# A change to a kernel

A Trainium2 kernel in raw Bass. Each change is traced through the code before it is run; then its result is given, and at the end why.

## The inputs

From the reference program:

~~~python
D_MODEL = 1024
BATCH = 1
SEQ = 128
DEPTH = 1
DEC_BATCH = 1
DEC_SEQ = 128
PAST_LEN = 128
GRID_W = 64
N_HEADS = 8
HEAD_K = D_MODEL // N_HEADS
HEAD_V = D_MODEL // N_HEADS
HGRN_K = N_HEADS * HEAD_K
HGRN_V = N_HEADS * HEAD_V
CHUNK = 16
CONV_DIM = D_MODEL // 2
CONV_WIDTH = 31
N_EXPERTS = 64
N_GROUPS = 8
TOPK_GROUPS = 4
TOP_K = 8
EXPERT_FF = 256
SHARED_FF = 256
ROUTED_SCALE = 2.5
N_MOD = 6
EPS = 1e-6
IN_COLS = 3 * HGRN_K + 2 * HGRN_V + 2 * CONV_DIM + 2 * D_MODEL
kernel_name = 'hybrid_hgrn2_conformer_moe_prefix_diffusion'
_drawn_inputs = setup_inputs
def setup_inputs(seed: int = 0) -> dict:
    key = jax.random.key(seed)
    ks = jax.random.split(key, 32)
    def nrm(k, shape, scale):
        return jax.random.normal(k, shape, jnp.float32) * scale
    d = D_MODEL
    return {
        'x_prompt': nrm(ks[0], (BATCH, SEQ, d), 1.0),
        'x_sample': nrm(ks[1], (DEC_BATCH, DEC_SEQ, d), 1.0),
        'state_hgrn': nrm(ks[2], (DEC_BATCH, DEPTH, 2, N_HEADS, HEAD_K, HEAD_V), 0.3),
        'c': nrm(ks[3], (DEC_BATCH, d), 1.0),
        'c_ctx': nrm(ks[4], (d,), 1.0),
        'w_ada': nrm(ks[5], (DEPTH, d, N_MOD * d), 0.5 * d ** -0.5),
        'b_ada': nrm(ks[6], (DEPTH, N_MOD * d), 0.02),
        'norm1_g': 1.0 + nrm(ks[7], (DEPTH, d), 0.02),
        'w_in': nrm(ks[8], (DEPTH, d, IN_COLS), d ** -0.5),
        'hgrn_lb_logits': nrm(ks[9], (DEPTH, 2, HGRN_K), 0.5),
        'hgrn_norm_g': 1.0 + nrm(ks[10], (DEPTH, HGRN_V), 0.02),
        'w_proj_hgrn': nrm(ks[11], (DEPTH, HGRN_V, d), HGRN_V ** -0.5),
        'conv_dw_w': nrm(ks[12], (DEPTH, CONV_WIDTH, CONV_DIM), CONV_WIDTH ** -0.5),
        'conv_dw_b': nrm(ks[13], (DEPTH, CONV_DIM), 0.02),
        'conv_norm_g': 1.0 + nrm(ks[14], (DEPTH, CONV_DIM), 0.02),
        'conv_norm_b': nrm(ks[15], (DEPTH, CONV_DIM), 0.02),
        'w_proj_conv': nrm(ks[16], (DEPTH, CONV_DIM, d), CONV_DIM ** -0.5),
        'w_out': nrm(ks[17], (DEPTH, d, d), d ** -0.5),
        'norm2_g': 1.0 + nrm(ks[18], (DEPTH, d), 0.02),
        'w_router': nrm(ks[19], (DEPTH, d, N_EXPERTS), d ** -0.5),
        'router_bias': nrm(ks[20], (DEPTH, N_EXPERTS), 0.01),
        'w_expert_gate_up': nrm(ks[21], (DEPTH, N_EXPERTS, d, 2 * EXPERT_FF), d ** -0.5),
        'w_expert_down': nrm(ks[22], (DEPTH, N_EXPERTS, EXPERT_FF, d), EXPERT_FF ** -0.5),
        'w_shared_gate_up': nrm(ks[23], (DEPTH, d, 2 * SHARED_FF), d ** -0.5),
        'w_shared_down': nrm(ks[24], (DEPTH, SHARED_FF, d), SHARED_FF ** -0.5),
        'final_norm_g': 1.0 + nrm(ks[25], (d,), 0.02),
    }
def setup_inputs(seed=0):
    import zlib
    import numpy as np
    out = dict(_drawn_inputs(seed))
    spreads = {}
    factors = {'state_hgrn': 8.0,
     'norm1_g': 2.875,
     'hgrn_norm_g': 6.231,
     'conv_dw_b': 19.177,
     'conv_norm_g': 29.614,
     'conv_norm_b': 37.912,
     'final_norm_g': 7.965,
     'norm2_g': 4.464,
     'router_bias': 3.184}
    for name, (base, spread) in spreads.items():
        noise = np.random.default_rng([zlib.crc32(name.encode()), seed]).standard_normal(out[name].shape)
        drawn = base * np.exp(spread * noise) if base else spread * noise
        out[name] = jnp.asarray(drawn.astype(out[name].dtype))
    for name, factor in factors.items():
        out[name] = (out[name] * factor).astype(out[name].dtype)
    return out
~~~

## The kernel

This version passes the check below. Parts that the changes do not touch are left out, as marked.

~~~python
from contextlib import ExitStack
import concourse.bass as bass
from concourse import mybir
from concourse.alu_op_type import AluOpType as ALU
ACT = mybir.ActivationFunctionType
F32 = mybir.dt.float32
F32R = mybir.dt.float32r
I32 = mybir.dt.int32
U32 = mybir.dt.uint32
AX = mybir.AxisListType.X
P = 128
D = 1024
KD = D // P
NS = 2
T = NS * P
# ... lines 16 to 20 left out
EPS = 1e-6
CW = 31
CC = 4
# ... lines 24 to 61 left out
PLACES = [-16, -8, 152, 160, 168, 112, 120, 88, 16, 24, 80, 144, 32, 40, 48, 0, 8, 72, 56, 96]
EXTRA_PLACES = 12
FINAL_PLACES = (17, 18, 19)
# ... lines 65 to 77 stand in the diff
X_ALL = X_RANK + NR
R_C, R_BADA, R_G1, R_G2, R_HG, R_LB = 0, 16, 64, 72, 80, 88
R_DWB, R_CNG, R_CNB = 104, 108, 112
R_ALL = 116
# ... lines 82 to 88 left out
        self.eng, self.sem, self.n = eng, sem, 0
# ... lines 90 to 93 left out
    def wait(self, n=None):
# ... lines 95 to 98 left out
def build(nc, A, outs):
    y_prompt, y_sample, new_state = outs
    ctx = ExitStack()
    with ctx:
# ... lines 103 to 128 left out
        x_gained = at("x_gained", 152, [P, KD, T])
# ... lines 130 to 138 left out
        consts = at("consts", 189, [P, C_ALL])
        vec = at("vec", 194.5, [P, P])
        small = at("small", 195, [P, 256])
        ones = at("ones", 196, [P, P])
        dw = at("dw", 196.5, [P, CW, CC])
# ... lines 144 to 187 left out
        bank = [pb(f"bank{i}") for i in range(8)]
# ... lines 189 to 192 left out
        gain1 = sm(16, 16)
# ... lines 194 to 196 left out
        csig = sm(80, 16)
        ssq = sm(96, 2)
# ... lines 199 to 203 left out
        mhalf = sm(136, 16)
# ... lines 205 to 207 left out
        b_col = small[0:NE, 166:168]
        u1_bias = sm(168, 8)
        ssqf_h = sm(186, 4)
        ssqf = sm(156, 2)
# ... lines 212 to 218 stand in the diff
        s_init = sem("init_done")
        own_dve, own_act = sem("own_dve"), sem("own_act")
        lb_done, s_u1_rest = sem("lower_bounds_done"), sem("u1_second_half_loaded")
        ssq_ready, rms_ready = sem("ssq_ready"), sem("rms_ready")
        s_pad, part_ready, part_copied = sem("pad_zeroed"), sem("ada_partial"), sem("ada_partial_copied")
        c_sig, c_silu = sem("c_sig"), sem("c_silu")
        xn_done = sem("xn_done")
        mod_ready, mod_done = sem("mod_ready"), sem("mod_done")
        proj_ready = sem("proj_ready")
        act_evac, dve_evac = sem("act_evac"), sem("dve_evac")
# ... lines 229 to 234 left out
        conv_done, mean_ready, cen_done, csq_done = map(sem, ("conv_done", "mean_ready", "centred", "conv_squared"))
        cvar_ready, cms_done, crms_done, cdiag_done = map(sem, ("cvar_ready", "cms_done", "crms_done", "cdiag_done"))
        cb_ready, cn_done, cs_done, cact_done = map(sem, ("conv_bcast_ready", "conv_normed", "conv_sig", "conv_act"))
# ... lines 238 to 240 left out
        o_hi_done, o_lo_done, m_hi_done, m_lo_done = map(sem, ("o_hi_done", "o_lo_done", "merged_hi_done", "merged_lo_done"))
# ... lines 242 to 246 left out
        b_ready, b_copied = map(sem, ("router_shift_ready", "router_shift_copied"))
        lg_done, inv_rms2_done, diag_inv_done = sem("logits_done"), sem("inverse_rms_done"), sem("inverse_rms_diag_done")
        h_hi_done = sem("h2_hi_done")
        sg_ready, sg_done, su_ready, act_s_done = map(sem, ("shared_gate_ready", "shared_silu_done", "shared_up_ready", "shared_act_done"))
# ... lines 251 to 257 left out
        cnt_ready, nx_done, end_ready, oh_done = map(sem, ("count_ready", "nx_done", "end_ready", "onehot_done"))
# ... lines 259 to 262 left out
        built, ga_ready, ga_evac, gbk_ready, gbk_evac = map(sem, ("built", "gather_a", "gather_a_evac", "gather_b", "gather_b_evac"))
# ... lines 264 to 267 left out
        y_done, x2_done, sqf_done, f_ssq, f_rms, out_done, s_out = map(sem, ("y_done", "x2_done", "x2_squared", "final_ssq", "final_rms", "out_done", "stored"))
# ... lines 269 to 313 left out
        def tile_of(name):
            src = blocks[number[name]][1]
# ... lines 316 to 327 left out
            eng.wait_ge(s_chunk[extra_place(b, part, item)], i * 16 + 16 * (LOADS_BEFORE_EXTRAS + 1 - NIT))
        def gu_tile(place):
            return chunk[place][:, :].rearrange("p (k f) -> p k f", k=4)
# ... lines 331 to 336 stand in the diff
                               ("og0", 2, "dve"), ("og1", 2, "dve"), ("ga0", 2, "act"), ("ga1", 2, "act"), ("gb0", 2, "act"),
# ... lines 338 to 343 stand in the diff
                else:
                    n_dve += 1
                    fills.append((name, j, dve_evac, n_dve))
        fill_no = {(name, j): n for n, (name, j, _, _) in enumerate(fills)}
        def fill_bank(name, j=0):
            return bank[fill_no[name, j] % 4]
        def released(eng, name):
            if name in split[:apart]:
                eng.wait_ge(w_lo_done, 4 * split.index(name) + 4)
            elif name[:3] == "ada":
                eng.wait_ge(part_ready, ADA.index(int(name[3:])) + 1)
            elif name == "u1":
                eng.wait_ge(u1_part_ready, 1)
            else:
                last = {"pc": ("pc3", 0)}.get(name, (name, 1))
                eng.wait_ge(proj_ready, fill_no[last] + 1)
        def evacuated(eng, name, j=0):
            eng.wait_ge(fills[fill_no[name, j]][2], fills[fill_no[name, j]][3])
        def filled(eng, name, j=0):
            eng.wait_ge(proj_ready, fill_no[name, j] + 1)
# ... lines 364 to 424 left out
        def _(sp):
            def load_block(name):
# ... lines 427 to 429 left out
                ks = slice(0, 4 if name == "u1" else tile_of(name).shape[1])
                sp.dma_start(tile_of(name)[:, ks, :], dict(blocks)[name][:, ks, :]).then_inc(s_w[place[name]], 16)
            def load_part(number, part, e):
                src = dn_src[e] if part == 2 else gu_src[e][:, 4 * part:4 * part + 4, :]
                dst = (dn_tile if part == 2 else gu_tile)(place_of(number))
                sp.dma_start(dst, src).then_inc(s_chunk[place_of(number)], 16)
# ... lines 436 to 438 left out
            for s, x in enumerate((A["x_prompt"], A["x_sample"])):
                sp.dma_start(x_tok[:, s, :], x[0]).then_inc(s_x, 16)
            for name, _ in blocks[:-2]:
                load_block(name)
# ... lines 443 to 449 stand in the diff
                        load_fixed(number)
            filled(sp, "gb1", 1)
            sp.dma_start(s0[:, :, :], A["state_hgrn"][0, 0].rearrange("a h k v -> k (a h) v")).then_inc(s_s0, 16)
            sp.wait_ge(g2_evac, 1)
            sp.dma_start(A["mod_rows"], mod_cols[:, :]).then_inc(s_g2_kept, 16)
            released(sp, "pc")
            sp.dma_start(w_r[:, :, :], A["w_router"][0].rearrange("(k p) e -> p k e", p=P)).then_inc(s_wr, 16)
            sp.dma_start(consts_x[:, :], A["consts_x"]).then_inc(s_wr, 16)
# ... lines 458 to 462 left out
            for number in range(EARLY_CHUNKS, 3 * FIXED):
                if number == 5:
                    sp.wait_ge(o_ready, 4)
                    sp.wait_ge(s_g2_kept, 16)
                    for s in range(NS):
                        sp.dma_start(shift_row[:, s, :].rearrange("p (k c) -> p k c", k=KD), mod_row(0, s)).then_inc(s_s0, 16)
# ... lines 469 to 492 left out
            def load_ranked(place, part, e):
                if part == 2:
                    src, dst = dn_src[bass.ds(e, 1)].rearrange("a p c d -> (a p) c d"), dn_tile(place)
                else:
                    src, dst = gu_src[bass.ds(e, 1)][:, :, 4 * part:4 * part + 4, :].rearrange("a p k f -> (a p) k f"), gu_tile(place)
                sp.dma_start(dst, src).then_inc(s_chunk[place], 16)
            sp.wait_ge(order_done, 1)
            for step in range(FIXED_STEPS, NSTEPS):
                if step == SHARED_STEP:
                    for half in range(2):
                        number = CHUNK_NO["shared gate and up", half]
                        freed(number - NCHUNK)
                        sp.dma_start(gu_tile(place_of(number)), cols(A["w_shared_gate_up"][0], 0)[:, 4 * half:4 * half + 4, :]).then_inc(s_chunk[place_of(number)], 16)
                if step == SHARED_DOWN:
                    number = CHUNK_NO["shared down"]
                    freed(number - NCHUNK)
                    sp.dma_start(dn_tile(place_of(number)), A["w_shared_down"][0].rearrange("(c p) d -> p c d", p=P)).then_inc(s_chunk[place_of(number)], 16)
                experts = []
                for part in range(3):
                    for item in range(ITEMS_OF[step]):
# ... lines 513 to 526 left out
                        for c, loaded_half in enumerate((s_chunk[place_of(number)], s_last_half)):
                            src = dn_src[bass.ds(experts[item], 1)][:, :, c:c + 1, :].rearrange("a p c d -> (a p) c d")
# ... lines 529 to 533 left out
            sp.dma_start(x1_back[:, :, :].rearrange("p k t -> p (k t)"), A["x1"]).then_inc(s_x1_back, 16)
            sp.dma_start(fin_g[:, :], A["final_norm_g"].rearrange("(a d) -> a d", a=1).broadcast_to([P, D])).then_inc(s_x, 16)
# ... lines 536 to 557 left out
        def _(pool):
# ... lines 559 to 562 left out
            nc.gpsimd.memset(mhalf, -0.5).then_inc(s_init, 1)
            nc.gpsimd.memset(ones[:, :], 1.0).then_inc(s_init, 1)
            nc.gpsimd.memset(upad[:, :, :, :], 0.0).then_inc(s_init, 1)
            pool.wait_ge(s_init, 3)
            pool.wait_ge(ssq_ready, 1)
            rsqrt(rms, ssq, 2).then_inc(rms_ready, 1)
            for half in range(2):
                pool.wait_ge(fk_done, 16 + 17 * half)
                c = slice(half * 4 * T, (half * 4 + 4) * T)
                nc.gpsimd.tensor_tensor(k_sum[:, c], qk[:, 2, c], qk[:, 3, c], ALU.add).then_inc(fk_done, 1)
# ... lines 573 to 577 left out
            for j in (1, 2):
# ... lines 579 to 582 left out
                nc.gpsimd.tensor_tensor(sq_sum[:, :], first, tmp[:, j % 2, :], ALU.add).then_inc(sq_summed, 1)
# ... lines 584 to 587 left out
                rsqrt(rmsf[:, s:s + 1], ssqf[:, s:s + 1], 1).then_inc(f_rms, 1)
        @block.scalar
        def _(act):
# ... lines 591 to 606 stand in the diff
                                     ACT.Copy).then_inc(act_evac, 1)
            copy_partials(0)
            act.wait_ge(s_init, 3)
            for j in (1, 3):
                act.wait_ge(gain1_done, j + 1)
                filled(act, f"h{j}")
                for kk in range(2):
                    for s in range(NS):
# ... lines 615 to 621 stand in the diff
                loaded(act, split[n])
                for q in quarters:
                    if n not in (0, apart + 1):
                        if split[n - 1][0] == "v" and q < 2:
                            act.wait_ge(w_used, used_by[n - 1] + 1)
                        elif split[n - 1][0] == "v":
                            filled(act, split[n - 1], 1)
                        elif q % 2:
                            filled(act, split[n - 1], q // 2)
                        else:
                            act.wait_ge(w_used, used_by[n - 1] + 1 + q // 2)
                    nc.scalar.activation(part_hi(n, q), tile_of(split[n])[:, :, q * P:(q + 1) * P], ACT.Copy).then_inc(w_hi_done, 1)
            def evacuate_u1(j):
                filled(act, "u1", j)
                for c in range(2):
# ... lines 637 to 650 stand in the diff
            nc.scalar.activation(u1_part[:, :], bank[6][:, :], ACT.Copy).then_inc(u1_part_ready, 1)
            evacuate_u1(1)
            split_hi(0, (2, 3))
            filled(act, "u2", 0)
            split_hi(1, (0, 1))
            act.wait_ge(mod_ready, 3)
            for j in range(2):
                filled(act, "u2", j)
                nc.scalar.activation(tmp[:, j, :], fill_bank("u2", j)[:, :], ACT.Sigmoid).then_inc(act_evac, 1)
# ... lines 660 to 663 left out
            for half in range(2):
                for j in range(2):
                    filled(act, f"q{half}", j)
                    nc.scalar.activation(heads(qk[:, 1, :], half, j), fill_bank(f"q{half}", j)[:, :], ACT.Copy).then_inc(act_evac, 1)
                    split_hi(split.index(f"q{half}") + 1, (2 * j, 2 * j + 1))
                for d, z in enumerate(("zf", "zb")):
                    for j in range(2):
                        filled(act, f"{z}{half}", j)
                        src = fill_bank(f"{z}{half}", j)[:, :]
                        nc.scalar.activation(heads(fg[:, d, :], half, j), src, ACT.Sigmoid)
                        nc.scalar.activation(heads(qk[:, 2 + d, :], half, j), src, ACT.Sigmoid, scale=-1.0).then_inc(act_evac, 1)
# ... lines 675 to 678 left out
                        for hh in range(2):
# ... lines 680 to 682 left out
                            nc.scalar.activation(fg[:, d, c], fg[:, d, c], ACT.Identity, scale=oml[:, i:i + 1], bias=lb[:, i:i + 1]).then_inc(fk_done, 1)
                            nc.scalar.activation(qk[:, 2 + d, c], qk[:, 2 + d, c], ACT.Copy, scale=oml[:, i:i + 1]).then_inc(fk_done, 1)
            def mix_keys(level):
# ... lines 686 to 692 left out
                nc.scalar.activation(dst[:, :, 1, :], halves(qk[:, 3, :], level)[:, :, 1, :], ACT.Copy).then_inc(mix_done, 1)
# ... lines 694 to 696 left out
            for half in range(2):
                for s in range(NS):
                    filled(act, f"v{half}", s)
                    nc.scalar.activation(v_tok[:, s, half * 512:(half + 1) * 512], fill_bank(f"v{half}", s)[:, :], ACT.Copy).then_inc(act_evac, 1)
# ... lines 701 to 705 left out
            act.wait_ge(cen_done, CC)
            nc.scalar.activation(upad_row[:, 0:CC * T], conv[:, :, :].rearrange("p c t -> p (c t)"), ACT.Square).then_inc(csq_done, 1)
# ... lines 708 to 802 left out
            act.dma_start(A["x1"], x_t[:, :, :].rearrange("p k t -> p (k t)")).then_inc(s_x1_kept, 16)
            act.wait_ge(lg_done, 1)
            nc.scalar.activation(score.rearrange("p s e -> p (s e)"), logits, ACT.Sigmoid).then_inc(lg_sig, 1)
            act.wait_ge(inv_rms2_done, 1)
            for s in range(NS):
                nc.scalar.activation(diag_inv[:, s * P:(s + 1) * P], ident, ACT.Copy, scale=inv_rms2[:, s:s + 1]).then_inc(diag_inv_done, 1)
            for j in range(4):
                filled(act, "hr", j)
                s, hf = j // 2, j % 2
                src = fill_bank("hr", j)[:, :].rearrange("t (k p) -> t k p", k=KD)
                ps = slice(64 * hf, 64 * hf + 64)
                nc.scalar.activation(h_hi[:, s, :, ps], src, ACT.Copy, scale=rms2[:, s:s + 1]).then_inc(h_hi_done, 1)
            def gathered(part, n, src=bank[0]):
                act.wait_ge(ga_ready, n)
                nc.scalar.activation(xg[:, 2 * part:2 * part + 2, :].rearrange("p k n -> p (k n)"), src[:, :], ACT.Copy).then_inc(ga_evac, 1)
# ... lines 818 to 820 left out
            def gate(b, n):
# ... lines 822 to 824 left out
                nc.scalar.activation(act_t[:, :, :].rearrange("p c n -> p (c n)"), bank[2 + b][:, 0:2 * P], ACT.Copy).then_inc(t_evac, 1)
# ... lines 826 to 828 left out
            def result_hi(b, n, y_hi=y_hi):
                for h in range(2):
                    act.wait_ge(dn_done, n * 2 + (h + 1))
                    nc.scalar.activation(y_hi[h][:, :], bank[(3 - b, 2 + b)[h]][:, :], ACT.Copy).then_inc(hi_ready, 1)
            for n in range(NSTEPS):
# ... lines 834 to 840 left out
                if n == 0:
                    act.wait_ge(spread2, 1)
                    nc.scalar.activation(inv2[:, :], bank[7][:, 0:T], ACT.Copy).then_inc(inv2_done, 1)
# ... lines 844 to 852 left out
            def final_squares():
                for s in range(NS):
                    for hf in range(2):
# ... lines 856 to 858 left out
                        nc.scalar.activation(fin_sq[:, s, c], fin[:, s, c], ACT.Square, scale=1.0 / 32, accum_out=ssqf_h[:, j:j + 1]).then_inc(sqf_done, 1)
            extras(act, n_extra, lambda: gathered_next(NIT - 1), extra_pair, final_squares)
        @block.vector
# ... lines 862 to 868 stand in the diff
                            vec[:, R_C:R_C + 16].rearrange("p (s k) -> p s k", s=NS), ALU.mult).then_inc(c_silu, 1)
            own.step(V.tensor_tensor(oml, vec[:, R_LB:R_LB + 16], vec[:, R_LB:R_LB + 16], ALU.subtract))
# ... lines 871 to 878 stand in the diff
            def modulation(j0, j1, ready, n):
                dve.wait_ge(mod_ready, ready)
                at_ = ada_sums_at[ready - 1]
                sums = bank[7][:, at_:at_ + 2 * (j1 - j0)].rearrange("p (c i s) -> p s i c", c=4, s=NS)
                for s in range(NS):
                    last = V.tensor_tensor(mod_v[:, j0:j1, s].rearrange("p (i c) -> p i c", c=4), sums[:, s],
                                           vec[:, R_BADA + j0:R_BADA + j1].rearrange("p (i c) -> p i c", c=4), ALU.add)
                    last.then_inc(mod_done, 1)
                dve.wait_ge(mod_done, n)
            def gains(dst, scale, gain):
                g = dst.rearrange("p (k s) -> p k s", s=NS)
                for s in range(NS):
                    own.step(V.scalar_tensor_tensor(g[:, :, s], mod_v[:, scale:scale + 8, s], 1.0, vec[:, gain:gain + 8], ALU.add, ALU.mult))
# ... lines 892 to 895 left out
            for j in (0, 2):
                modulation(8 + 2 * j, 12 + 2 * j, 1 + j // 2, 2 + j)
                for s in range(NS):
                    V.scalar_tensor_tensor(gain1.rearrange("p (k s) -> p k s", s=NS)[:, 2 * j:2 * j + 4, s], mod_v[:, M_SC1 + 2 * j:M_SC1 + 2 * j + 4, s], 1.0,
                                           vec[:, R_G1 + 2 * j:R_G1 + 2 * j + 4], ALU.add, ALU.mult).then_inc(gain1_done, 1)
                dve.wait_ge(gain1_done, 2 + j)
                filled(dve, f"h{j}")
                for kk in range(2):
                    for s in range(NS):
# ... lines 905 to 911 stand in the diff
            evacuated(dve, "h3")
            for k in range(KD):
                dve.wait_ge(h1_hi_done, k + 1)
                for s in range(NS):
# ... lines 916 to 922 stand in the diff
                split_lo(1, (2 * j, 2 * j + 1))
                if j == 0:
                    dve.wait_ge(u1_bias_ready, 1)
# ... lines 926 to 928 left out
                for c in range(2):
                    for s in range(NS):
                        uu = upad[:, 2 * j + c, s, PAD:PAD + P]
                        b = 2 * (2 * j + c) + s
# ... lines 933 to 938 stand in the diff
            for w in range(CW):
                if w in before_tap:
                    split_lo(*before_tap[w])
                for c in range(CC):
                    dst = conv[:, c, :].rearrange("p (s t) -> p s t", s=NS)
                    src = upad[:, c, :, w:w + P]
                    tap = dw[:, w, c:c + 1]
                    if w == 0:
                        ins = V.tensor_scalar(dst, src, tap, vec[:, R_DWB + c:R_DWB + c + 1], ALU.mult, ALU.add)
                    else:
                        own.wait(marks[CC * (w - 1) + c])
                        ins = V.scalar_tensor_tensor(dst, src, tap, dst, ALU.mult, ALU.add)
                    if w < CW - 1:
# ... lines 952 to 954 left out
                if w == CW - 4:
                    split_lo(apart, (0, 1))
# ... lines 957 to 963 stand in the diff
                    dve.wait_ge(sc_ready, n + 1)
                    src = bank[4 + n % 2][:, :].rearrange("p (a t) -> p a t", a=4)
                    dst = att[:, 4 * g:4 * g + 4, :]
                    if level < 0:
                        V.copy_predicated(dst, ident.unsqueeze(1).broadcast_to([P, 4, P]).bitcast(U32), src).then_inc(sc_used, 1)
                    else:
                        V.copy_predicated(dst, mask_of[level].bitcast(U32), src).then_inc(sc_used, 1)
# ... lines 971 to 979 left out
            for c in range(CC):
                V.scalar_tensor_tensor(conv[:, c, :], bank[6][:, 0:T], -1.0 / (CC * P), conv[:, c, :], ALU.mult, ALU.add).then_inc(cen_done, 1)
            def og_gate(half):
                for j in range(2):
# ... lines 984 to 989 left out
                    ins.then_inc(dve_evac, 1)
# ... lines 991 to 1098 left out
            for j in range(4):
# ... lines 1100 to 1102 left out
                for kk in range(2):
# ... lines 1104 to 1110 left out
                    for s in range(NS):
                        k = 2 * j + kk
                        dst = x_t[:, k, s * P:(s + 1) * P]
                        src = bank[4][:, s * P:(s + 1) * P] if k == KD - 1 else fill_bank(*key)[:, kk * T + s * P:kk * T + (s + 1) * P]
# ... lines 1115 to 1170 left out
            def h_rest(j):
                dve.wait_ge(h_hi_done, j + 1)
                s, hf = j // 2, j % 2
                src = fill_bank("hr", j)[:, :].rearrange("t (k p) -> t k p", k=KD)
                ps = slice(64 * hf, 64 * hf + 64)
                V.scalar_tensor_tensor(h_lo[:, s, :, ps], src, rms2[:, s:s + 1], h_hi[:, s, :, ps].bitcast(F32), ALU.mult, ALU.subtract).then_inc(dve_evac, 1)
# ... lines 1177 to 1200 left out
            V.tensor_tensor(mask, rep, selm, ALU.not_equal).then_inc(lg_mask, 1)
            filled(dve, "hr", 1)
            h_rest(0)
# ... lines 1204 to 1210 stand in the diff
                h_rest(j)
            def gathered(part, n, src=bank[1]):
                dve.wait_ge(gbk_ready, n)
                V.tensor_copy(xg[:, 2 * part:2 * part + 2, :].rearrange("p k n -> p (k n)"), src[:, :]).then_inc(gbk_evac, 1)
            dve.wait_ge(cnt_ready, 2)
            own.mark(V.scalar_tensor_tensor(key_row[0:NE, :], bank[5][0:NE, 192:192 + NE], 64.0, consts[0:NE, C_KEY:C_KEY + NE], ALU.mult, ALU.add))
            own.step(V.scalar_tensor_tensor(key_col[0:NE, :], bank[5][0:NE, 128:129], 64.0, consts[0:NE, C_KEYCOL:C_KEYCOL + 1], ALU.mult, ALU.add))
            own.step(V.tensor_scalar(above[0:NE, :], key_row[0:NE, :], key_col[0:NE, 0:1], None, ALU.is_gt))
            own.step(V.tensor_reduce(rank_e[0:NE, :], above[0:NE, :], AX, ALU.add))
# ... lines 1220 to 1239 left out
            V.tensor_reduce(nxt[0:NE, 4:5], nxt[0:NE, 0:4], AX, ALU.add).then_inc(nx_done, 1)
# ... lines 1241 to 1250 left out
            def tables():
# ... lines 1252 to 1259 left out
                V.scalar_tensor_tensor(hotb[0:NE, RANKED:NR], hotb[0:NE, RANKED:NR], size[0:NE, 3:4], hot[0:NE, RANKED:NR], ALU.add, ALU.mult).then_inc(oh_done, 1)
# ... lines 1261 to 1343 left out
            def mean_square(s):
                dve.wait_ge(sqf_done, 2 * s + 2)
                V.scalar_tensor_tensor(ssqf[:, s:s + 1], ssqf_h[:, 2 * s:2 * s + 1], EPS, ssqf_h[:, 2 * s + 1:2 * s + 2], ALU.add, ALU.add).then_inc(f_ssq, 1)
            def final_norm(s):
                dve.wait_ge(f_rms, s + 1)
                dve.wait_ge(s_x, 48)
# ... lines 1350 to 1366 left out
        def _(pe):
# ... lines 1368 to 1370 left out
            def open_fill(name, j=0):
                n = fill_no[name, j]
                if n >= 4:
                    pe.wait_ge(fills[n - 4][2], fills[n - 4][3])
                return bank[n % 4]
            pe.wait_ge(s_cst, 16)
# ... lines 1377 to 1383 left out
            def ada_partial(j):
                g = ada_group_of[j]
                first, n = ADA_GROUPS[g]
                arrived(f"ada{ADA[j]}")
                if g >= 2 and j == first:
                    pe.wait_ge(part_copied, g - 1)
                w = tile_of(f"ada{ADA[j]}")
                window = slice(14 - 2 * (j - first), 46 - 2 * (j - first))
                for k in range(KD):
                    q = k % 4
                    ins = mm(bank[4 + g % 2][32 * q:32 * q + 32, :], c_pad[:, k, window], w[:, k, :], start=(j == first and k < 4), stop=(j == first + n - 1 and k >= 4))
                ins.then_inc(part_ready, 1)
            def ada_sums(g):
                pe.wait_ge(part_copied, g + 1)
                n = 2 * ADA_GROUPS[g][1]
                for c in range(4):
                    col = ada_sums_at[g] + c * n
                    ins = mm(bank[7][:, col:col + n], tmp[:, g % 2, c * P:(c + 1) * P], consts[:, C_SUM:C_SUM + n], start=True, stop=True)
                ins.then_inc(mod_ready, 1)
            pe.wait_ge(s_x, 32)
# ... lines 1404 to 1410 stand in the diff
                to_channels((f"h{j}", 0), xn, j).then_inc(proj_ready, 1)
            ada_sums(0)
            for j in range(2, 4):
                to_channels((f"h{j}", 0), xn, j).then_inc(proj_ready, 1)
            def project(name, rhs, kk=KD, parts=range(2), before_k=None, after_k=None):
                arrived(name)
                w = tile_of(name)
                for j in parts:
                    b = open_fill("pc3", 0) if (name, j) == ("pc", 3) else open_fill(name, j)
                    for c in range(2):
                        col = (2 * j + c) * P
                        for k in range(kk):
# ... lines 1423 to 1426 left out
                            ins = mm(b[:, c * T:(c + 1) * T], w[:, k, col:col + P], rhs[:, k, :], start=(k == 0), stop=(k == kk - 1))
                            if k == kk - 1 and c == 1:
                                ins.then_inc(proj_ready, 1)
            def project_parts(name, q):
                n = split.index(name)
                b = open_fill(name, q // 2) if q % 2 == 0 else fill_bank(name, q // 2)
                out = b[:, (q % 2) * T:(q % 2 + 1) * T]
                pe.wait_ge(w_lo_done, 4 * n + q + 1)
                for k in range(KD):
# ... lines 1436 to 1442 stand in the diff
                    ins = mm(out, part_hi(n, q)[:, k, :], h1_lo[:, k, :], start=False, stop=(k == KD - 1))
                ins.then_inc(proj_ready if q % 2 else w_used, 1)
            def project_split(name, x_hi, x_lo, hi_done, lo_done, late=False, after=None):
                n = split.index(name)
                for q in range(4):
                    b = open_fill(name, q // 2) if q % 2 == 0 else fill_bank(name, q // 2)
# ... lines 1449 to 1452 left out
                    for ks in (range(0, 6), range(6, 8)):
                        if late and q == 0:
                            pe.wait_ge(hi_done, 3 + ks[0] // 6)
                            pe.wait_ge(lo_done, 3 + ks[0] // 6)
# ... lines 1457 to 1498 left out
                    ins.then_inc(sc_ready, 1)
            def u1_quarter(q, ks):
# ... lines 1501 to 1527 stand in the diff
                g = k % 4
                ins = mm(bank[6][32 * g:32 * g + 32, :], shift_pad[:, k, :], tile_of("u1")[:, k, :], start=(k < 4), stop=(k >= 4))
            ins.then_inc(u1_part_ready, 1)
            for name in ("u2", "q0", "zf0", "zb0", "q1", "zf1", "zb1"):
                for q in range(4):
                    project_parts(name, q)
                if name == "u2":
                    pe.wait_ge(u1_part_ready, 2)
                    for c in range(4):
                        ins = mm(bank[6][:, 2 * c:2 * c + 2], u1_part[:, c * P:(c + 1) * P], consts[:, C_SUM:C_SUM + NS], start=True, stop=True)
# ... lines 1538 to 1540 left out
            for level, name in zip(range(-1, LEVELS), ("v0", "v1", "og0", "og1", "ga0", "ga1", "gb0", "gb1")):
# ... lines 1542 to 1555 left out
                if level == -1:
                    pe.wait_ge(conv_done, CC)
                    pe.wait_ge(s_init, 3)
# ... lines 1559 to 1575 left out
            pe.wait_ge(cact_done, CC)
# ... lines 1577 to 1580 left out
            pe.wait_ge(s_s0, 16)
# ... lines 1582 to 1616 left out
            project("pc", conv, kk=CC, parts=(3,))
            for g in range(1, 4):
                heads_to_channels(g)
# ... lines 1620 to 1626 stand in the diff
            project_split("ph1", o_hi, o_lo, o_hi_done, o_lo_done)
            pe.wait_ge(b_copied, 1)
            for s in range(NS):
                ins = mm(bank[6][:, s * NE:(s + 1) * NE], b_col[:, s:s + 1].broadcast_to([NE, P]), consts[0:NE, C_ID:C_ID + NE], start=True, stop=True)
# ... lines 1631 to 1650 left out
            def add_shift(j):
                s, hf = j // 2, j % 2
                pe.wait_ge(diag_inv_done, s + 1)
                mm(by_weight_row(fill_bank("hr", j), 1)[0], diag_inv[:, s * P:(s + 1) * P], shift_row[:, s, hf * 512:(hf + 1) * 512], start=False, stop=True).then_inc(proj_ready, 1)
# ... lines 1655 to 1674 left out
            pe.wait_ge(s_s0, 48)
# ... lines 1676 to 1925 left out
COLUMNS = ["c_ctx", "c", "b_ada", "norm1_g", "norm2_g", "hgrn_norm_g", "hgrn_lb_logits", "conv_dw_b", "conv_norm_g", "conv_norm_b", "conv_dw_w"]
# ... lines 1927 to 1948 left out
def kernel(**inputs):
# ... lines 1950 to 1954 left out
    for name in INPUTS:
        array = np.ascontiguousarray(inputs[name])
        arrays[f"in_{name}"] = array
        aps[name] = nc.dram_tensor(f"in_{name}", array.shape, mybir.dt.from_np(array.dtype), kind="ExternalInput").ap()
    columns = np.concatenate([np.asarray(inputs[name]).reshape(-1, P) for name in COLUMNS])
    arrays["in_columns"] = np.ascontiguousarray(columns.T)
    aps["columns"] = nc.dram_tensor("in_columns", (P, R_ALL + CW * CC), F32, kind="ExternalInput").ap()
    arrays["in_consts"] = constants()
    aps["consts"] = nc.dram_tensor("in_consts", (P, C_ALL), F32, kind="ExternalInput").ap()
    arrays["in_consts_x"] = routing_constants()
    aps["consts_x"] = nc.dram_tensor("in_consts_x", (P, X_ALL), F32, kind="ExternalInput").ap()
    aps["mod_rows"] = nc.dram_tensor("mod_rows_kept", (NS * KD, 2 * P), F32, kind="Internal").ap()
    aps["x1"] = nc.dram_tensor("x1_kept", (P, KD * T), F32, kind="Internal").ap()
# ... lines 1968 to 1972 left out
~~~

## The check

Each version is built for the chip and then run in the instruction-level simulator with its race detector on. The run must end, and the outputs must be finite and agree with the reference within bounds. A version can fail by a data race, a semaphore race, a deadlock, NaN or inf, wrong values, a read of memory that it has not written, or a refusal by the build. The simulator fills memory that was never written with NaN and refuses most reads of bytes that still belong to an earlier tile.

## Change 1, to the kernel above

~~~diff
--- before.py
+++ after.py
@@ -65,13 +65,13 @@
 LOADS_BEFORE_EXTRAS = (len(CHUNK_NO) - EXTRA_PLACES) // NCHUNK + 1
 assert len(RANK_OF) == RANKED and len(CHUNK_NO) == 3 * NE + 3 and len(PLACES) == NCHUNK
 assert len(CHUNK_NO) % NCHUNK >= EXTRA_PLACES
-C_ID, C_MASK = 0, P
+C_ID, C_SUM = 0, P
+C_MASK = C_SUM + 8 * NS
 C_TRI = C_MASK + LEVELS * P
 C_TRIE = C_TRI + P
 C_LT = C_TRIE + NE
 C_ECOL = C_LT + 64
-C_SUM = C_ECOL + 1
-C_KEY = C_SUM + 8 * NS
+C_KEY = C_ECOL + 1
 C_KEYCOL = C_KEY + NE
 C_ALL = C_KEYCOL + 1
 X_IOTA, X_RANK = 0, P + 1
@@ -212,7 +212,7 @@
         rmsf = sm(158, 2)
         nwork = small[0:1, 162:163].bitcast(I32)
         mod_v = mod[:, :, :]
-        s_x, s_cst, s_rows, s_s0, s_wr = map(sem, ("x_and_final_gain_loaded", "identity_loaded", "columns_and_constants_loaded", "s0_then_shift_rows_loaded", "masks_router_and_routing_consts_loaded"))
+        s_x, s_cst, s_rows, s_s0, s_wr = map(sem, ("x_and_final_gain_loaded", "identity_and_sums_loaded", "columns_loaded", "s0_then_shift_rows_loaded", "constants_taps_router_and_routing_consts_loaded"))
         gain1_done, u1_bias_ready, u1_part_ready = map(sem, ("gain1_done", "u1_bias_ready", "u1_bias_rows_made_then_copied"))
         s_w = [sem(f"ring_loaded{i}") for i in range(4)]
         s_chunk = [sem(f"chunk_loaded{i}") for i in range(NCHUNK)]
@@ -331,6 +331,7 @@
         def dn_tile(place):
             return chunk[place][:, :].rearrange("p (c d) -> p c d", c=2)
         fills, n_act, n_dve = [], 0, 0
+        first_block_scaled = {}
         for name, n, by in ([(f"xt{j}", 1, "act") for j in range(4)] + [(f"h{j}", 1, ("dve", "act")[j % 2]) for j in range(4)]
                             + [("u1", 2, "act"), ("u2", 2, "act"), ("q0", 2, "act"), ("zf0", 2, "act"), ("zb0", 2, "act"),
                                ("q1", 2, "act"), ("zf1", 2, "act"), ("zb1", 2, "act"), ("v0", 2, "act"), ("v1", 2, "act"),
@@ -338,6 +339,9 @@
                                ("gb1", 2, "act"), ("pc", 3, "dve"), ("kt", 4, "act"), ("pc3", 1, "dve"), ("st", 4, "act"), ("ph0", 2, "dve"), ("ph1", 2, "dve"), ("wo0", 2, "dve"), ("wo1", 2, "dve"),
                                ("hr", 4, "dve")]):
             for j in range(n):
+                if name[0] == "h" and name != "hr":
+                    first_block_scaled[name] = (n_act if by == "act" else n_dve) + 1
+                    n_act, n_dve = n_act + (by == "act"), n_dve + (by == "dve")
                 if by == "act":
                     n_act += 1
                     fills.append((name, j, act_evac, n_act))
@@ -443,7 +447,8 @@
                 if name == "ada3":
                     sp.dma_start(tile_of("u1")[:, 4:KD, :], dict(blocks)["u1"][:, 4:KD, :]).then_inc(s_u1_rest, 16)
                 if name == "ada4":
-                    sp.dma_start(consts[:, C_MASK:C_TRI], A["consts"][:, C_MASK:C_TRI]).then_inc(s_wr, 16)
+                    sp.dma_start(consts[:, C_MASK:C_ALL], A["consts"][:, C_MASK:C_ALL]).then_inc(s_wr, 16)
+                    sp.dma_start(dw[:, :, :].rearrange("p w c -> p (w c)"), A["columns"][:, R_ALL:R_ALL + CW * CC]).then_inc(s_wr, 16)
                     sp.dma_start(b_router[:, :], A["router_bias"].broadcast_to([P, NE])).then_inc(s_wr, 16)
                 if name == "zb1":
                     for number in range(EARLY_CHUNKS):
@@ -591,16 +596,16 @@
             own = Own(act, own_act)
             act.dma_start(consts[:, C_ID:C_MASK], A["consts"][:, C_ID:C_MASK]).then_inc(s_cst, 16)
             act.dma_start(vec[:, 0:R_ALL], A["columns"][:, 0:R_ALL]).then_inc(s_rows, 16)
-            act.dma_start(dw[:, :, :].rearrange("p w c -> p (w c)"), A["columns"][:, R_ALL:R_ALL + CW * CC]).then_inc(s_rows, 16)
-            act.dma_start(consts[:, C_TRI:C_ALL], A["consts"][:, C_TRI:C_ALL]).then_inc(s_rows, 16)
-            act.wait_ge(s_rows, 48)
-            nc.scalar.activation(csig, vec[:, R_C:R_C + 16], ACT.Sigmoid).then_inc(c_sig, 1)
+            act.wait_ge(s_init, 1)
+            nc.scalar.activation(small[:, 184:185], mhalf[:, 0:1], ACT.Sigmoid)
             def copy_partials(g):
                 act.wait_ge(part_ready, sum(ADA_GROUPS[g]))
                 nc.scalar.activation(tmp[:, g % 2, :], bank[4 + g % 2][:, :], ACT.Copy).then_inc(part_copied, 1)
             act.wait_ge(s_x, 32)
             for s in range(NS):
                 own.mark(nc.scalar.activation(xn[:, s, :], x_tok[:, s, :], ACT.Square, accum_out=ssq[:, s:s + 1]))
+            act.wait_ge(s_rows, 16)
+            nc.scalar.activation(csig, vec[:, R_C:R_C + 16], ACT.Sigmoid).then_inc(c_sig, 1)
             for j in range(4):
                 filled(act, f"xt{j}")
                 nc.scalar.activation(x_t[:, 2 * j:2 * j + 2, :].rearrange("p k t -> p (k t)"), fill_bank(f"xt{j}")[:, :],
@@ -615,7 +620,7 @@
                         k = 2 * j + kk
                         src = fill_bank(f"h{j}")[:, kk * T + s * P:kk * T + (s + 1) * P]
                         ins = nc.scalar.activation(x_gained[:, k, s * P:(s + 1) * P], src, ACT.Copy, scale=gain1[:, 2 * k + s:2 * k + s + 1])
-                ins.then_inc(act_evac, 1)
+                    ins.then_inc(act_evac, 1)
                 if j == 1:
                     copy_partials(1)
             def split_hi(n, quarters):
@@ -637,14 +642,14 @@
                     ins = nc.scalar.activation(upad[:, 2 * j + c, :, PAD:PAD + P],
                                                fill_bank("u1", j)[:, c * T:(c + 1) * T].rearrange("p (s t) -> p s t", s=NS), ACT.Copy)
                 ins.then_inc(act_evac, 1)
+            evacuate_u1(0)
             copy_partials(2)
-            evacuate_u1(0)
             act.wait_ge(mod_done, 6)
             for k in range(KD):
                 for s in range(NS):
                     ins = nc.scalar.activation(h1_hi[:, k, s * P:(s + 1) * P], x_gained[:, k, s * P:(s + 1) * P], ACT.Identity, bias=mod_v[:, M_SH1 + k, s:s + 1])
                 ins.then_inc(h1_hi_done, 1)
-                if k == 3:
+                if k == 1:
                     split_hi(0, (0,))
             split_hi(0, (1,))
             act.wait_ge(u1_part_ready, 1)
@@ -862,7 +867,9 @@
         def _(dve):
             own = Own(dve, own_dve)
             V = nc.vector
-            dve.wait_ge(s_rows, 48)
+            dve.wait_ge(own_act, 2)
+            V.tensor_scalar(ssq, ssq, 1.0 / D, EPS, ALU.mult, ALU.add).then_inc(ssq_ready, 1)
+            dve.wait_ge(s_rows, 16)
             dve.wait_ge(c_sig, 1)
             dve.wait_ge(s_pad, 1)
             V.tensor_tensor(c_pad[:, :, 14:14 + NS].rearrange("p k s -> p s k"), csig.rearrange("p (s k) -> p s k", s=NS),
@@ -871,8 +878,6 @@
             own.step(V.tensor_scalar(oml, oml, 1.0, None, ALU.add))
             own.step(V.tensor_tensor(lb, oml, oml, ALU.subtract))
             V.tensor_scalar(oml, lb, -1.0, 1.0, ALU.mult, ALU.add).then_inc(lb_done, 1)
-            dve.wait_ge(own_act, 2)
-            V.tensor_scalar(ssq, ssq, 1.0 / D, EPS, ALU.mult, ALU.add).then_inc(ssq_ready, 1)
             dve.wait_ge(rms_ready, 1)
             for s in range(NS):
                 V.tensor_scalar(xn[:, s, :], x_tok[:, s, :], rms[:, s:s + 1], None, ALU.mult).then_inc(xn_done, 1)
@@ -905,7 +910,7 @@
                         k = 2 * j + kk
                         src = fill_bank(f"h{j}")[:, kk * T + s * P:kk * T + (s + 1) * P]
                         ins = V.tensor_scalar(x_gained[:, k, s * P:(s + 1) * P], src, gain1[:, 2 * k + s:2 * k + s + 1], None, ALU.mult)
-                ins.then_inc(dve_evac, 1)
+                    ins.then_inc(dve_evac, 1)
             modulation(0, 8, 3, 6)
             dve.wait_ge(s_pad, 2)
             V.tensor_copy(shift_pad[:, :, 0:NS], mod_v[:, M_SH1:M_SH1 + KD, :]).then_inc(mod_done, 1)
@@ -916,7 +921,7 @@
                     c = slice(s * P, (s + 1) * P)
                     ins = V.scalar_tensor_tensor(h1_lo[:, k, c], x_gained[:, k, c], mod_v[:, M_SH1 + k, s:s + 1], h1_hi[:, k, c].bitcast(F32), ALU.add, ALU.subtract)
                 ins.then_inc(h1_lo_done, 1)
-                if k == 3:
+                if k == 1:
                     split_lo(0, (0,))
             split_lo(0, range(1, 4))
             for j in range(2):
@@ -933,6 +938,7 @@
                         ins = V.scalar_tensor_tensor(uu, uu, u1_bias[:, b:b + 1], sg[:, c, s], ALU.add, ALU.mult)
                 ins.then_inc(u_gated, 1)
             dve.wait_ge(u_gated, 2)
+            dve.wait_ge(s_wr, 48)
             marks = []
             parts = [(n, (2 * j, 2 * j + 1)) for n in range(2, apart) for j in range(2)]
             before_tap = {(5 * n + 1) // 2: part for n, part in enumerate(parts)}
@@ -957,7 +963,7 @@
                 if w == CW - 3:
                     split_lo(apart, (2, 3))
             mask_of = [consts[:, C_MASK + P * lv:C_MASK + P * (lv + 1)].unsqueeze(1).broadcast_to([P, 4, P]) for lv in range(LEVELS)]
-            dve.wait_ge(s_wr, 32)
+            dve.wait_ge(s_wr, 48)
             def score_tiles(level, groups=range(4)):
                 for g in groups:
                     n = 4 * (level + 1) + g
@@ -1204,7 +1210,7 @@
             dve.wait_ge(lg_mask, 1)
             dve.wait_ge(cnt_ready, 1)
             own.step(V.scalar_tensor_tensor(posm, bank[4][:, 0:NS * NE].rearrange("p (s e) -> p s e", s=NS), 1.0, mask, ALU.add, ALU.mult))
-            dve.wait_ge(s_wr, 64)
+            dve.wait_ge(s_wr, 80)
             one_hots(0)
             for j in (1, 2, 3):
                 filled(dve, "hr", j // 2 * 2 + 1)
@@ -1404,7 +1410,6 @@
             for j in range(4):
                 to_channels((f"xt{j}", 0), x_tok, j).then_inc(proj_ready, 1)
             pe.wait_ge(c_silu, 1)
-            pe.wait_ge(s_rows, 48)
             ada_partial(0)
             pe.wait_ge(xn_done, 2)
             for j in range(2):
@@ -1436,7 +1441,6 @@
                     if (n, q) == (0, 0):
                         pe.wait_ge(h1_hi_done, k + 1)
                     mm(out, part_hi(n, q)[:, k, :], h1_hi[:, k, :], start=(k == 0), stop=False)
-                for k in range(KD):
                     mm(out, part_lo(n, q)[:, k, :], h1_hi[:, k, :], start=False, stop=False)
                 pe.wait_ge(h1_lo_done, KD)
                 for k in range(KD):
@@ -1501,27 +1505,29 @@
                 b = open_fill("u1", q // 2) if (q % 2, ks[0]) == (0, 0) else fill_bank("u1", q // 2)
                 w = tile_of("u1")
                 for k in ks:
-                    if q == 0:
+                    if q == 0 and k % 2 == 0:
+                        pe.wait_ge(fills[fill_no[f"h{k // 2}", 0]][2], first_block_scaled[f"h{k // 2}"])
+                    elif q == 0:
                         evacuated(pe, f"h{k // 2}")
                     ins = mm(b[:, (q % 2) * T:(q % 2 + 1) * T], w[:, k, q * P:(q + 1) * P], x_gained[:, k, :],
                              start=(q % 2 == 0 and k == 0), stop=(q % 2 == 1 and k == KD - 1))
-                if q % 2 and ks[-1] == KD - 1:
+                if q % 2 and KD - 1 in ks:
                     ins.then_inc(proj_ready, 1)
             arrived("u1")
-            u1_quarter(0, range(0, 4))
+            u1_quarter(0, (0, 2, 1, 3))
             u1_quarter(1, range(0, 4))
             ada_partial(1)
             u1_quarter(2, range(0, 4))
             ada_sums(1)
             u1_quarter(3, range(0, 4))
+            pe.wait_ge(s_u1_rest, 16)
+            u1_quarter(0, (4, 6, 5, 7))
             ada_partial(2)
-            pe.wait_ge(s_u1_rest, 16)
-            u1_quarter(0, range(4, 8))
-            u1_quarter(1, range(4, 6))
+            u1_quarter(1, range(4, 8))
+            u1_quarter(2, range(4, 6))
             ada_partial(3)
-            u1_quarter(1, range(6, 8))
+            u1_quarter(2, range(6, 8))
             ada_sums(2)
-            u1_quarter(2, range(4, 8))
             u1_quarter(3, range(4, 8))
             pe.wait_ge(mod_done, 7)
             for k in range(KD):
@@ -1620,7 +1626,7 @@
             for j in range(4):
                 final_states(j)
             project_split("ph0", o_hi, o_lo, o_hi_done, o_lo_done, late=True)
-            pe.wait_ge(s_wr, 64)
+            pe.wait_ge(s_wr, 80)
             for k in range(KD):
                 ins = mm(bank[6][0:NE, 0:NS], w_r[:, k, :], mod_v[:, M_SH2 + k, :], start=(k == 0), stop=(k == KD - 1))
             ins.then_inc(b_ready, 1)
~~~

### Trace

1. Hunks in order.
 - Constants: `C_SUM` moves to 128, `C_MASK` to 144, and `C_KEY` follows `C_ECOL`.
 - Semaphore labels change.
 - `fills` gains `first_block_scaled` and one extra count for each `h0..h3`.
 - SP at `ada4` loads `C_MASK:C_ALL` and `dw` on `s_wr`.
 - ACT drops two loads, adds a Sigmoid into `small[:, 184:185]`, and computes `csig` after the squares.
 - ACT and DVE increment `act_evac`/`dve_evac` once per `kk`.
 - `evacuate_u1(0)` comes before `copy_partials(2)`. The first split quarter moves from k==3 to k==1.
 - DVE computes `ssq` first and waits `s_rows` 16. It waits `s_wr` 48 before the taps and 48 after them, and 80 in routing. PE waits 80.
 - PE drops `s_rows`, merges two k loops, reorders the u1 quarters, and delays `ada_partial(2)` and `(3)`.

2. Layout. Total width is unchanged: `C_SUM`'s 16 columns only move. The first ACT load, `C_ID:C_MASK`, now covers 144 columns, identity and sums. PE reads `consts[:, C_SUM:C_SUM + n]` in `ada_sums`. The removed PE wait on `s_rows` 48 used to cover those bytes; `pe.wait_ge(s_cst, 16)` near the start covers them now. `constants()` and the definition of `ident` are left out. The printed slices use names such as `C_ID:C_ID + NE`, which survive the move.

3. Late constants. Does anything read the tail before `s_wr`? The mask views are read after `dve.wait_ge(s_wr, 48)`. The key columns are read by DVE after `s_wr` 80 and `cnt_ready`. The readers of `C_TRI`, `C_TRIE` and `C_ECOL` are left out. No printed line reads them early.

4. Count of `s_wr`: constants 16, taps 32, `b_router` 48, `w_r` 64, `consts_x` 80. Could `w_r` fill a wait for 48? SP issues it after `filled(sp, "gb1", 1)`. PE reaches gb1 only past `pe.wait_ge(conv_done, CC)` and the score levels, which follow both DVE waits. Thus 48 means exactly the first three loads. Both waits for 80 need all five.

5. Count of `s_rows`: one printed load remains, of `vec[:, 0:R_ALL]`, so 16 is complete. Both printed waits ask for 16, and PE's wait is gone. `dw` is read in `tap`, after the new `dve.wait_ge(s_wr, 48)`.

6. Could that earlier DVE wait close a cycle through SP? The `ada4` load goes into a ring of four, and SP waits for an earlier tile's release. For a block in `split[:apart]` that is `w_lo_done`, 4n+4. Blocks 0 and 1 (u2 and the next) are split before the taps, by `split_lo(0, ...)` and `split_lo(1, ...)`. Blocks 2 to `apart`-1 are split inside the taps through `before_tap`. The cycle exists only if SP must see block 2 released before it reaches `ada4`. Since block 2 is zf0, `ada4` would have to be, or stand behind, the block that next takes zf0's tile in the ring. The order of `blocks` is left out. The printed SP tests run `ada3`, `ada4`, `zb1`, which fits an earlier place but does not prove it. This stays an open risk, with no printed line making the cycle.

7. ACT start. `act.wait_ge(s_init, 1)` is met by the `mhalf` memset, the first of three `s_init` increments on Pool. Each core works through its shares in order, and completion needs all eight, so the first increment belongs to that memset. The scratch column 184 lies outside `u1_bias` (168 to 175) and `ssqf_h` (186 to 189). Other `sm` lines are left out.

8. DVE start. `own_act` 2 comes from the two Square marks, which stand behind `s_init` 1 and `s_x` 32. DVE then releases Pool through `ssq_ready`. ACT next waits `s_rows` 16 and raises `c_sig`, which DVE awaits afterwards. No engine waits backwards here. `xn` is rewritten only after `rms_ready`, which is behind both squares.

9. Evacuation counts. xt0..3 take act 1 to 4. h0: first 1, full 2 on DVE. h1: first 5, full 6 on ACT. h2: first 3, full 4 on DVE. h3: first 7, full 8 on ACT. The increment inside `for kk` fires twice per tile, after both `s` writes. `name != "hr"` excludes the later fill. u1 then takes 9 and 10 on ACT, with `evacuate_u1(0)` still before `(1)`.

10. u1 order. Quarter 0 runs k = 0, 2, 1, 3. k=0 waits dve 1 and k=2 waits act 5; k=1 waits dve 2 and k=3 waits act 6. Later k=4 waits dve 3, k=6 act 7, k=5 dve 4, k=7 act 8. Each matches the block read. Quarters 1 to 3 follow quarter 0 for each k half.

11. PSUM flags. Quarter 0's k=0 is first and sets start. Quarter 1 shares the bank without start and finds its bits clear, so it overwrites and then accumulates, as the Trainium skill's PSUM page describes for disjoint columns. Quarters 2 and 3 do the same in the next bank. `open_fill` is called only with `ks[0] == 0` on even quarters. `KD - 1 in ks` is true once for quarter 1 and once for quarter 3: two `proj_ready` increments, in order.

12. Delayed partials. `s_u1_rest` is issued in SP's `ada3` iteration. `modulation(8, 12)` and `(12, 16)` use the first two partials, so `ada3` is partial 1, already consumed on PE. Waiting for the rest before partial 2 therefore depends on nothing later. Quarter 0's second half needs h3. That needs gain1 4, then `ada_sums(1)`, which is earlier on PE. `evacuate_u1(0)` waits for quarter 1, which now ends before partial 3, and then `copy_partials(2)` runs. `ada_sums(2)` follows; no cycle.

13. Split at k==1. ACT's `split_hi(0, (0,))` has n = 0, so it waits only for the load. If the u2 slot needs u1 released, PE reaches `u1_part_ready` through `mod_done` 7, which DVE raises before its h1 loop. DVE's low part needs only that high part.

14. Merged loop. `w_lo_done` is waited for before the loop, so `part_lo` is ready. At k=0 the high product starts and the low product accumulates. The `h1_hi_done` k+1 wait precedes both reads. The `h1_lo` group with stop is unchanged.

15. Weighing. Layout, counts, flags and orders all close on printed lines. The riskiest new access is the `dw` read in the taps, closed by `dve.wait_ge(s_wr, 48)`. What remains is a possible deadlock should `ada4` stand late in `blocks`, or an unseen stale count. The forecast is a pass.

Verdict before the run: it passes the check (chance of passing: 77 in 100).

### Result

The version passed the check. It also gave the right result on a Trainium2 chip.

## Why change 1 passed

A near version failed with a data race:

~~~text
PsumBankConflict: PSUM bank conflict (core 0): DVE READ(bank0) and the earlier Activation READ(bank0) both use PSUM bank 0, partitions 0-31, and nothing orders them: the earlier instruction is Activation instruction #12 and engine DVE is only synchronized with Activation instructions through #11.
Prior Instruction I-2076 : ACT Activation wait:S[proj_ready]>=5 out=[dt.float32@x_gained_74_set+256:[[2048, 128], [1, 128]]] in=[dt.float32@bank0_set+256:[[512, 128], [1, 128]], 0, dt.float32@small_88_set+18:[[256, 128], [1, 1]], 0] func=ActivationFunctionType.Copy 
[cut]
~~~

From that version to this one (the hunks that bear on the fault; 3 others are left out):

~~~diff
--- before.py
+++ after.py
@@ -332,6 +332,6 @@
             return chunk[place][:, :].rearrange("p (c d) -> p c d", c=2)
         fills, n_act, n_dve = [], 0, 0
-        even_block_scaled = {}
-        for name, n, by in ([(f"xt{j}", 1, "act") for j in range(4)] + [(f"h{j}", 1, "both") for j in range(4)]
+        first_block_scaled = {}
+        for name, n, by in ([(f"xt{j}", 1, "act") for j in range(4)] + [(f"h{j}", 1, ("dve", "act")[j % 2]) for j in range(4)]
                             + [("u1", 2, "act"), ("u2", 2, "act"), ("q0", 2, "act"), ("zf0", 2, "act"), ("zb0", 2, "act"),
                                ("q1", 2, "act"), ("zf1", 2, "act"), ("zb1", 2, "act"), ("v0", 2, "act"), ("v1", 2, "act"),
@@ -613,12 +613,13 @@
             copy_partials(0)
             act.wait_ge(s_init, 3)
-            for j in range(4):
-                act.wait_ge(gain1_done, 2 + j // 2 * 2)
+            for j in (1, 3):
+                act.wait_ge(gain1_done, j + 1)
                 filled(act, f"h{j}")
-                k = 2 * j + 1
-                for s in range(NS):
-                    src = fill_bank(f"h{j}")[:, T + s * P:T + (s + 1) * P]
-                    ins = nc.scalar.activation(x_gained[:, k, s * P:(s + 1) * P], src, ACT.Copy, scale=gain1[:, 2 * k + s:2 * k + s + 1])
-                ins.then_inc(act_evac, 1)
+                for kk in range(2):
+                    for s in range(NS):
+                        k = 2 * j + kk
+                        src = fill_bank(f"h{j}")[:, kk * T + s * P:kk * T + (s + 1) * P]
+                        ins = nc.scalar.activation(x_gained[:, k, s * P:(s + 1) * P], src, ACT.Copy, scale=gain1[:, 2 * k + s:2 * k + s + 1])
+                    ins.then_inc(act_evac, 1)
                 if j == 1:
                     copy_partials(1)
@@ -904,8 +905,9 @@
                                            vec[:, R_G1 + 2 * j:R_G1 + 2 * j + 4], ALU.add, ALU.mult).then_inc(gain1_done, 1)
                 dve.wait_ge(gain1_done, 2 + j)
-                for k in (2 * j, 2 * j + 2):
-                    filled(dve, f"h{k // 2}")
+                filled(dve, f"h{j}")
+                for kk in range(2):
                     for s in range(NS):
-                        src = fill_bank(f"h{k // 2}")[:, s * P:(s + 1) * P]
+                        k = 2 * j + kk
+                        src = fill_bank(f"h{j}")[:, kk * T + s * P:kk * T + (s + 1) * P]
                         ins = V.tensor_scalar(x_gained[:, k, s * P:(s + 1) * P], src, gain1[:, 2 * k + s:2 * k + s + 1], None, ALU.mult)
                     ins.then_inc(dve_evac, 1)
~~~

The place that could most easily break is the early release of half an h tile. PE may start on the first block of a tile while the second is still being scaled, and the bank holding both must have one reader engine, or an order between its readers.

The passing code keeps `("dve", "act")[j % 2]`, with `for j in (1, 3):` on ACT and `for j in (0, 2):` on DVE. Banks 0 and 2 (h0, h2) are read by DVE, and banks 1 and 3 (h1, h3) by ACT. `ins.then_inc` inside `for kk` counts each block on that one engine. PE's waits match: dve 1 to 4 and act 5 to 8.

The near version split every tile by block. DVE read the even block and ACT the odd one. h0 is the fifth fill, so it is in bank 0 at `proj_ready` 5. I-2076 reads bank0+256 with column 18 of `small`, which is `gain1` column 2: k=1, s=0. DVE's read of k=0 has no order against it.

Two engines must not use one bank and quadrant at once, reads included. The message states it, and the Trainium skill's PSUM page says the same and measured it on the chip. The near version on a chip: not run.

The trace in hindsight. The forecast was right. Steps 9 and 10 decided it: recounted, act 5 to 8 and dve 1 to 4 match each block, and u1 takes act 9 and 10.

The gap is that no step asked which engines read each h bank. Step 9 lists the owners but does not use them, and step 15 names the `dw` read as the riskiest instead.

Step 6 left the place of `ada4` open, and the result settles that no deadlock follows. Step 3 (readers of `C_TRI`), step 7 (other `sm` columns) and step 12 (`ADA` order) rested in part on left-out lines, and the clean run settles those too.

To carry over. When a change releases a PSUM tile in parts or divides its evacuation, check which engines read each bank: different columns do not separate ACT and DVE in one bank and quadrant. Then recount the per-block increments against every wait.
